# A change to a kernel

A Trainium2 kernel in raw Bass. Each change is traced through the code before it is run; then its result is given, and at the end why.

## The inputs

From the reference program:

~~~python
D_MODEL = 1024
BATCH = 1
SEQ = 512
DEPTH = 2
N_MIXERS = 2
N_LRU_LAYERS = (DEPTH + 1) // 2
N_FOX_LAYERS = DEPTH // 2
EPS = 1e-6
LRU_WIDTH = 1536
LRU_BLOCKS = 12
LRU_BLOCK_W = LRU_WIDTH // LRU_BLOCKS
CONV_WIDTH = 4
LRU_C = 8.0
FOX_HEADS = 16
FOX_HEAD_DIM = 64
FOX_WIDTH = FOX_HEADS * FOX_HEAD_DIM
Q_BLOCK = 128
NEG_INF = -1e30
D_CONV = D_MODEL
CONV_WIDTH_2 = 3
RET_HEADS = 4
RET_QK_DIM = 128
RET_V_DIM = 256
RET_QK = RET_HEADS * RET_QK_DIM
RET_V = RET_HEADS * RET_V_DIM
CHUNK = 128
ROPE_BASE = 10000.0
D_FF = 4 * D_MODEL
MAX_START = 1024
IN_SIZES = (D_CONV, D_CONV, D_CONV, RET_QK, RET_QK, RET_V, RET_V, D_MODEL, D_MODEL)
D_IN = 3 * D_CONV + 2 * RET_QK + 2 * RET_V + 2 * D_MODEL
_drawn_inputs = setup_inputs
def setup_inputs(seed=0):
    out = dict(first_inputs(seed))
    for name, value in second_inputs(seed + 1).items():
        if name != "x":
            out[name + "_2"] = value
    return out
def setup_inputs(seed=0):
    import zlib
    import numpy as np
    out = dict(_drawn_inputs(seed))
    spreads = {}
    factors = {'lru_ba': 8.0,
     'lru_bx': 8.0,
     'ret_norm_2': 7.135,
     'norm_final_2': 8.05,
     'norm_mlp_2': 3.457}
    for name, (base, spread) in spreads.items():
        noise = np.random.default_rng([zlib.crc32(name.encode()), seed]).standard_normal(out[name].shape)
        drawn = base * np.exp(spread * noise) if base else spread * noise
        out[name] = __import__('jax').numpy.asarray(drawn.astype(out[name].dtype))
    for name, factor in factors.items():
        out[name] = (out[name] * factor).astype(out[name].dtype)
    return out
~~~

## The kernel

This version passes the check below. Parts that the changes do not touch are left out, as marked.

~~~python
import math
from contextlib import ExitStack
import numpy as np
import concourse.bass as bass
from concourse import mybir
from concourse.alu_op_type import AluOpType as ALU
F32 = mybir.dt.float32
F32R = mybir.dt.float32r
BF16 = mybir.dt.bfloat16
I32 = mybir.dt.int32
ACT = mybir.ActivationFunctionType
AX_X = mybir.AxisListType.X
# ... lines 13 to 23 left out
HD = 64
# ... lines 25 to 34 left out
KT = 2
CW = KT * 512
RING = 4
# ... lines 38 to 59 left out
B11, T1, T2, B21, T3, B22, T4 = range(7)
SEVEN = (B11, T1, T2, B21, T3, B22, T4)
# ... lines 62 to 71 left out
def two_pi_parts():
    parts, rest = [], 2 * math.pi
    for _ in range(3):
        unit = 2.0 ** (math.floor(math.log2(rest)) - 7)
        parts.append(math.floor(rest / unit) * unit)
# ... lines 77 to 79 left out
    def __init__(self, kind, chunks=0, turns=0, incs=None, **args):
        self.kind, self.chunks, self.turns, self.args = kind, chunks, turns, args
# ... lines 82 to 84 left out
        self.name, self.value, self.body = name, value, body
# ... lines 86 to 126 left out
def schedule():
    def s(kind, chunks=0, turns=0, stats=False, **args):
# ... lines 129 to 155 left out
        return Step(kind, chunks, turns, incs, stats=stats, **args)
# ... lines 157 to 163 left out
    def last_product(chunks, k, gain, **args):
        first, second = norm(gain)
        return [s("residual", chunks, 1, k=k, j=0, **args), first,
                s("residual", chunks, 1, k=k, j=1, **args), second]
    def gates(n):
        at = {"b": n // 2, "half": n % 2}
# ... lines 170 to 183 left out
    for n, step in enumerate(lru):
# ... lines 185 to 201 left out
    scores = [s("ret_scores", 0, 1, hh=0), s("ret_scores", 0, 1, hh=1)]
    outs = [s("ret_out", 0, 1)]
    v, g_, gb, turn = s("v", 4, 1, to="ret"), s("g", 4, 1), s("gb", 4, 1), s("ret_turn", 0, 1)
    def retention(**args):
        return [s("enter"), Bind("half", 0, [s("qk", 4, 1, True), v, *scores, g_, *outs]),
                Bind("half", 1, [v]), Bind("half", 0, [turn]), Bind("half", 1, [s("qk", 4, 1), g_, *scores]),
                Bind("half", 0, [gb]), Bind("half", 1, [*outs, gb, turn]),
                Bind("half", 0, [s("mix", rest=True), s("ret_proj", 4, 1, led=True, **args)]), Bind("half", 1, [s("ret_proj", 4, 1)])]
    def rest():
        def both(**args):
            return [s("cc", 0, 1, seven=True, **args), s("cu", 0, 1, seven=True)]
        return [Bind("half", 0, [*both(mixing=True), s("ga", 0, 1, seven=True), s("cb", 4, 1, owing=True)]),
                Bind("half", 1, [*both(), s("cb", 4, 1), s("ga", 4, 1)]),
                s("merge", 4, 1, j=0), s("merge", 4, 1, j=1), *last_product(4, "m", "mlp"),
                Bind("quarter", 0, [*first_up(), *down(True)]),
                *(Bind("quarter", n, [*up(), *down()]) for n in range(1, QUARTERS - 1))]
    def last_quarter(*work):
        return Bind("quarter", QUARTERS - 1, [*up(), *work])
    first = Bind("layer", 0, [*retention(rescale=True), *rest(),
                              last_quarter(*last_product(4, "y", "next", scaled=True))])
    last = Bind("layer", 1, [*retention(), *rest(),
                             last_quarter(s("residual", 4, 1, k="y", j=0, scaled=True), s("squares"),
                                          s("residual", 4, 1, k="y", j=1, apart=True, scaled=True))])
    items = lru + fox + [first, last, s("final")]
    working = [step for step, _ in flat(items) if step.chunks]
    for step, after in zip(working, working[1:]):
        if step.args.get("seven"):
            after.args["led"] = True
            step.args["paired"] = bool(after.args.get("seven"))
    return items
def flat(items, env=None):
    for item in items:
        if isinstance(item, Bind):
            yield from flat(item.body, {**(env or {}), item.name: item.value})
        else:
            yield item, {**(env or {}), **item.args}
# ... lines 238 to 248 stand in the diff
            free[slot] = math.inf
            return slot
        steps = [(step.chunks, bool(step.args.get("seven"))) for step, _ in flat(items)]
        for chunks, seven in steps + [(AHEAD, False)]:
            if not seven:
                for _ in range(chunks):
                    self.operand.append((None, len(self.raw_slot), None))
                    free[load()] = len(self.operand)
# ... lines 257 to 264 stand in the diff
COUNTED = ("turn", "chunk", "used", "a_hi", "a_lo", "act_out", "vec", "stats", "sumsq_read", "halves", "seeds", "sums", "mixes")
def step_delta(step):
    out = {k: step.incs.get(k, 0) for k in COUNTED}
    out["turn"], out["chunk"] = step.turns, step.chunks
    out["used"] = step.chunks if step.args.get("part") == "open" else max(step.chunks - 1, 0)
    out["halves"] = step.kind == "last_head"
    return out
def delta(item):
    if isinstance(item, Step):
        return step_delta(item)
    total = {k: 0 for k in COUNTED}
    for x in item.body:
        for k, v in delta(x).items():
            total[k] += v
    return total
class Tally:
    def __init__(self):
        self.fixed = {k: 0 for k in COUNTED}
        self.loops = []
        self.mark = {}
        self.fresh_stats = False
        self.fresh_raw_sum = False
    def value(self, name, plus=0, times=1):
        return times * self.fixed[name] + plus
    def var(self, name):
        return next(v for n, v in reversed(self.loops) if n == name)
    def walk(self, items, emit):
        for item in items:
            if isinstance(item, Step):
                before = dict(self.fixed)
                emit(item)
                assert self.fixed == before
                for k, v in step_delta(item).items():
                    self.fixed[k] += v
                continue
            self.loops.append((item.name, item.value))
            self.walk(item.body, emit)
            self.loops.pop()
def build(nc, stream, xT, vecs, consts, positions, outT):
    steps = schedule()
    chunks = Chunks(steps)
    half_filled, first_chunk = set(), 0
    for item in steps:
        if isinstance(item, Step) and item.kind == "gates":
            half_filled.add(first_chunk)
        first_chunk += delta(item)["chunk"]
    assert stream.shape[0] == chunks.n_raw
    ctx = ExitStack()
    with ctx:
        def sb(name, shape, dt):
            return ctx.enter_context(nc.sbuf_tensor(name, shape, dt))
        def sem(name):
            return ctx.enter_context(nc.semaphore(name))
# ... lines 318 to 324 left out
        w_raw = sb("w_raw", [P, RING, CW], F32)
        w_hi = sb("w_hi", [P, RING, CW], F32R)
        w_lo = sb("w_lo", [P, RING, CW], F32R)
# ... lines 328 to 344 left out
        bank = [ctx.enter_context(nc.psum_tensor(f"bank{i}", [P, SEQ], F32)) for i in range(8)]
# ... lines 346 to 354 left out
        at = LT * SEQ + 4 * (SEQ + CONV1 - 1)
# ... lines 356 to 444 left out
            return last_two(hh)[:, at:at + n]
        def last_two(hh):
            if hh % 3 == 2:
                return fq[:, HEADS // 4 - 1, 0:3 * P]
            at = tri(2)[0]
            return other_t[:, at - SEQ:] if hh % 3 else own_t[:, at:]
        def turned_bank(j):
            return bank[4 + j] if j < 3 else bank[6][:, 2 * P:3 * P]
        def xc_slot(b, n):
            return 4 * b + n
        def tri(j):
            start = sum(SEQ - P * i for i in range(j))
            return start, SEQ - P * j
        inputs_in = sem("inputs_in")
        vecs_in = sem("vecs_in")
        raw_half = sem("raw_half")
        hi_half = sem("hi_half")
        lo_half = sem("lo_half")
        x_in = [sem(f"x_in{k}") for k in range(DT)]
        decay_in = sem("decay_in")
        raw_loaded = [sem(f"raw_loaded{i}") for i in range(RING)]
        hi_ready = sem("hi_ready")
        lo_ready = sem("lo_ready")
        chunk_used = sem("chunk_used")
        bank_ready = sem("bank_ready")
        evacuated = sem("evacuated")
        a_hi = sem("a_hi")
        a_lo = sem("a_lo")
        act_out = sem("act_out")
        vec = sem("vec")
        stats_ready = sem("stats_ready")
        sumsq_read = sem("sumsq_read")
        consts_ready = sem("consts_ready")
        rates_v = sem("rates_v")
        rates_a = sem("rates_a")
        norm_ready = sem("norm_ready")
# ... lines 481 to 486 stand in the diff
        mixed_lo = sem("mixed_lo")
        scores_ready = sem("scores_ready")
        max_ready = sem("max_ready")
        exp_ready = sem("exp_ready")
        probs_ready = sem("probs_ready")
        turned = sem("turned")
        turned_act = sem("turned_act")
        turned_vec = sem("turned_vec")
        o_ready = sem("o_ready")
        o_begun = sem("o_begun")
        o_copied = sem("o_copied")
        out_ready = sem("out_ready")
        stored = sem("stored")
        block = ctx.enter_context(nc.Block())
        def norm_banks(T):
            own = 4 * (T.fixed["turn"] % 2)
            return bank[own], bank[own + 1]
        def used_columns(T, n):
            return CW // 2 if T.fixed["chunk"] + n in half_filled else CW
        def wait(eng, s, value):
            if not isinstance(value, int) or value > 0:
                eng.wait_ge(s, value)
        @block.sync
        def _(sp):
            def load_x(k):
                sp.dma_start(x[:, k, :], xT[k * P:(k + 1) * P, :]).then_inc(x_in[k], 16)
            load_x(0)
            sp.dma_start(w_raw[:, 0, 0:CW // 2], stream[0, :, 0:CW // 2]).then_inc(raw_half, 16)
            load_x(1)
            sp.dma_start(w_raw[:, 0, CW // 2:CW], stream[0, :, CW // 2:CW]).then_inc(raw_loaded[0], 16)
            for c in range(1, RING):
                sp.dma_start(w_raw[:, c, :], stream[c, :, :]).then_inc(raw_loaded[c], 16)
                load_x(2 * c)
                load_x(2 * c + 1)
            sp.dma_start(pcol[:, :], consts[:, K_INVF:K_INVF + 2 + HEADS]).then_inc(inputs_in, 16)
            sp.dma_start(ident[:, :], consts[:, K_IDENT:K_IDENT + P]).then_inc(inputs_in, 16)
            sp.dma_start(junk[:, :], consts[:, K_MASK:K_MASK + P]).then_inc(inputs_in, 16)
# ... lines 524 to 529 stand in the diff
                sp.dma_start(outT[k * P:(k + 1) * P, :], x[:, k, :]).then_inc(stored, 16)
            sp.wait_ge(stored, 16 * DT)
        @block.gpsimd
        def _(pool):
            T = Tally()
            for item in steps:
                if isinstance(item, Step) and item.kind == "trig":
                    pool.wait_ge(o_copied, HEADS // 2)
                    pool.dma_start(decay, consts[:, K_DECAY:K_DECAY + RH * SEQ]
                                   .rearrange("p (a b) -> p a b", a=RH)).then_inc(decay_in, 16)
# ... lines 540 to 545 stand in the diff
            def begin_turn(plus=0):
                wait(pe, evacuated, T.value("turn", 4 * (plus - 1), 4))
                stats_bank_free()
                raw_sum_bank_free()
                return 4 * ((T.fixed["turn"] + plus) % 2)
            def stats_bank_free():
                if T.fresh_stats:
                    pe.wait_ge(sumsq_read, T.value("stats"))
                    T.fresh_stats = False
            def raw_sum_bank_free():
                if T.fresh_raw_sum:
                    pe.wait_ge(raw_sum_read, 1)
                    T.fresh_raw_sum = False
            def bank_free(step, n):
                if T.fixed["turn"] < 2:
                    return
                if T.fixed["turn"] - 2 in sevens:
                    pe.wait_ge(evacuated, T.value("turn", -4, 4))
                    return
                in_one_bank = step.kind == "fk" and T.fixed["turn"] == T.mark["forget"] + 2
                wait(pe, evacuated, T.value("turn", -4 if in_one_bank else n + 1 - 8, 4))
            def product(step, tile, ready=None, tokens_out=False):
                part = step.args.get("part")
                set_ = 4 * (T.fixed["turn"] % 2)
                k_at = KT * step.args.get("done", step.chunks if part == "close" else 0)
                for c in range(step.chunks):
                    slot = (T.fixed["chunk"] + c) % RING
                    if step.args["stats"] and c == step.chunks - 1:
                        statistics(4 - set_)
                        T.fresh_stats = True
                    if step.args.get("rescale") and c == step.chunks - 1:
                        wait(pe, evacuated, T.value("turn", 0, 4))
                        pe.matmul(bank[4 - set_ + 2][:, :], ones[:, :], raw_sum, start=True, stop=True)\
                            .then_inc(raw_sum_ready, 1)
                        T.fresh_raw_sum = True
                    leading = T.fixed["chunk"] == 0 and c == 0
                    if leading:
                        first_tile()
                    else:
                        pe.wait_ge(lo_ready, T.value("chunk", c + 1))
                    if step.args.get("apart") and c == step.chunks - 1:
                        bank_by_bank(slot, set_, [tile(k_at + KT * c + kt) for kt in range(KT)])
                        continue
                    for kt in range(KT):
                        k = k_at + KT * c + kt
                        if leading and kt == 0:
                            continue
                        if leading and kt == 1:
                            pe.wait_ge(lo_ready, 1)
# ... lines 595 to 597 left out
                        first = k == 0
                        last = part != "open" and c == step.chunks - 1 and kt == KT - 1
                        for n in range(4):
                            if first:
# ... lines 602 to 607 left out
                            if tokens_out:
# ... lines 609 to 611 left out
                                pe.matmul(out, a_h[:, t], w_h, start=first, stop=False)
                                pe.matmul(out, a_h[:, t], w_l, start=False, stop=False)
                                mm = pe.matmul(out, a_l[:, t], w_h, start=False, stop=last)
                            else:
                                w = slice(kt * 512 + n * P, kt * 512 + n * P + P)
                                pe.matmul(out, w_hi[:, slot, w], streamed(a_h), start=first, stop=False)
                                pe.matmul(out, w_hi[:, slot, w], streamed(a_l), start=False, stop=False)
                                mm = pe.matmul(out, w_lo[:, slot, w], streamed(a_h), start=False, stop=last)
                            if last:
# ... lines 621 to 626 left out
            def seven_products(step):
                set_ = begin_turn()
                sevens.add(T.fixed["turn"])
                first, lent, sum_, last = (bank[set_ + n] for n in range(4))
# ... lines 631 to 635 left out
                plan = ((first, of_quarter(0, early_t), True, 0, None), (lent, of_mixed(0), True, 0, 0),
                        (sum_, of_mixed(1), False, 1, 1), (first, of_quarter(1, early_t), False, 1, None),
                        (sum_, of_mixed(2), False, 3, 2), (last, of_mixed(3), False, 3, 3),
                        (sum_, of_quarter(1, late_t), False, 4, None))
                for place, (to, tile, fresh, seeds, mix) in enumerate(plan):
                    slot = (T.fixed["chunk"] + place) % RING
                    pe.wait_ge(lo_ready, T.value("chunk", place + 1))
# ... lines 643 to 657 left out
                    if place < len(plan) - 1:
# ... lines 659 to 674 left out
            def bank_by_bank(slot, set_, tiles):
                for n in range(4):
                    out = bank[set_ + n][:, :]
                    for kt, (a_h, a_l) in enumerate(tiles):
# ... lines 679 to 723 left out
            def gates(step):
                b, half = step.args["b"], step.args["half"]
                slot = T.fixed["chunk"] % RING
                set_ = begin_turn()
                pe.wait_ge(a_lo, T.mark["xc", b])
                pe.wait_ge(lo_ready, T.value("chunk", 1))
# ... lines 730 to 737 left out
            def of_y(step):
                first = step.args.get("j", 0) == 0
# ... lines 740 to 747 left out
                def ready(k):
# ... lines 749 to 752 left out
                    elif step.args.get("scaled") and first:
                        pe.wait_ge(a_lo, T.mark["up", k // 4] + k % 4 + 1)
                    elif first:
                        pe.wait_ge(a_lo, T.value("a_lo", k + 1 - n_k))
                def all_ready(k):
                    if first and k == 0:
# ... lines 759 to 761 left out
            def forget(step):
# ... lines 763 to 765 left out
                slot = T.fixed["chunk"] % RING
                pe.wait_ge(lo_ready, T.value("chunk", 1))
# ... lines 768 to 776 left out
            def attention(step):
# ... lines 778 to 808 left out
                def value(pair, j):
                    for hh in (2 * pair, 2 * pair + 1):
                        rows = slice(HD * (hh % 2), HD * (hh % 2) + HD)
                        mm = pe.matmul(bank[7][rows, P * j:SEQ], v_tok[:, j, hh * HD:hh * HD + HD],
                                       probs_t(hh, j), start=j == 0, stop=j == TT - 1)
                    return mm
# ... lines 815 to 828 left out
                if step.kind == "attention":
                    for hh in range(HEADS // 2 - 1):
# ... lines 831 to 833 left out
                        elif hh % 2 == 0:
                            first_values(hh // 2 - 1)
                        elif hh > 2:
# ... lines 837 to 881 left out
            def whole_norm(step):
                pe.wait_ge(evacuated, T.value("turn", -4, 4))
                sums, spread = norm_banks(T)
                parts = ((last_sq[:, 2, :], act_out, T.value("act_out", -1)), (sumsq[:, :], vec, T.value("vec")),
                         (last_sq[:, 3, :], act_out, T.value("act_out")))
                for i, (squares, made, count) in enumerate(parts):
                    pe.wait_ge(made, count)
                    for t in range(TT):
                        mm = pe.matmul(sums[:, t:t + 1], squares[:, t * P:t * P + P], ones[:, 0:1],
                                       start=i == 0 and t == 0, stop=i == 2, skip_group_check=True)
                mm.then_inc(norm_ready, 1)
                pe.wait_ge(vec, T.value("vec", 1))
                for t in range(TT):
                    mm = pe.transpose(spread[:, t * P:t * P + P], rms_col[:, t:t + 1].to_broadcast([P, P]), ident[:, :])
                mm.then_inc(norm_ready, 1)
            def nothing(step):
                pass
            def prep(step):
                pe.wait_ge(consts_ready, MEMSETS)
                for _ in range(WARM):
                    pe.matmul(bank[7][:, 0:P], ones[:, :], ones[:, :], start=True, stop=True)
            kinds = {"prep": prep, "norm": norm, "x": of_h, "gates": gates, "lru_gate": of_h,
                     "residual": of_y, "forget": forget, "fq": of_h, "fk": of_h, "v": of_h,
                     "first_head": attention, "attention": attention, "last_turn": attention,
                     "last_head": attention, "fox_gate": fox_gate, "fold": nothing, "trig": nothing,
                     "log_sig": nothing, "cumulate": nothing, "rates": nothing, "enter": enter, "gate_mul": gate_mul, "conv": conv,
                     "taps": nothing, "input_gate": nothing, "scan": nothing, "squares": nothing,
                     "qk": of_h, "ret_scores": ret_scores, "ret_out": ret_out, "ret_turn": ret_turn,
                     "g": of_h, "gb": of_h, "ret_proj": of_y, "cc": seven_products, "cu": seven_products, "cb": of_h,
                     "ga": ga, "merge": of_y, "up": up, "mix": mix, "final": whole_norm}
            T.walk(steps, lambda step: kinds[step.kind](step))
        def split_slots(T, step):
            for n in range(AHEAD + bool(step.args.get("led")), AHEAD + step.chunks):
                yield n, (T.fixed["chunk"] + n) % RING
        def up_pair(n, t):
            return up_t[:, n:n + 2, t].rearrange("p n (a b) -> p n a b", a=2)
        def bank_pair(row):
            return row.rearrange("p (n b a) -> p n a b", n=2, a=2)
# ... lines 920 to 927 stand in the diff
            return AHEAD, (T.fixed["chunk"] + AHEAD) % RING
        @block.scalar
        def _(act):
            T = Tally()
            A = nc.scalar
            part_before = [None]
            def round_ahead(n, slot):
                raw, made = raw_of(T, n)
# ... lines 936 to 942 stand in the diff
            def split_ahead(step):
                opened = part_before[0] == "open"
                if step.chunks:
                    part_before[0] = step.args.get("part")
                for n, slot in [next_slot(T)] if runs_ahead(step) else split_slots(T, step):
                    if n == RING - 1 and not opened:
                        wait(act, bank_ready, T.value("turn", 0, 4))
                    else:
                        act.wait_ge(chunk_used, T.value("used", n - RING + 1))
                    round_ahead(n, slot)
            owed = []
            def pay(count=None):
                for _ in range(len(owed) if count is None else min(count, len(owed))):
                    owed.pop(0)()
            def seven(step):
                part_before[0] = None
                set_ = 4 * (T.fixed["turn"] % 2)
                first, lent, sum_, last = (bank[set_ + n][:, :] for n in range(4))
                slot = 4 * step.args.get("j", 0)
                before, done = T.value("turn", 0, 4), T.value("turn", 4, 4)
                def products(n):
                    act.wait_ge(chunk_used, T.value("used", n))
                def ahead(n):
                    round_ahead(n, (T.fixed["chunk"] + n) % RING)
                def keep(out, src):
                    A.activation(out, src, ACT.Copy).then_inc(seeded, 1)
                def mixed_highs():
                    for n in (2, 3):
                        mixed_high(step, n, T.value("sums", step.incs["sums"]))
                def tiles_out(src, t):
                    if step.kind == "up":
                        return A.activation(up_pair(0, t), bank_pair(src), ACT.Relu)
                    if step.kind == "ga":
                        return A.activation(ga_pair(T.var("half"), 0, t), bank_pair(src), ACT.Copy)
                    return A.activation(z_pair(0, t), bank_pair(src), ACT.Copy)
                def first_out():
# ... lines 979 to 984 left out
                    tiles_out(first, slice(0, SEQ // 2)).then_inc(evacuated, 1)
# ... lines 986 to 989 left out
                keep(sum_, first)
                if step.kind == "up" and step.args.get("mixing"):
# ... lines 992 to 996 left out
                    keep(last, sum_)
# ... lines 998 to 1006 left out
                else:
# ... lines 1008 to 1015 left out
                    keep(last, sum_)
# ... lines 1017 to 1033 left out
                outs, made, next_slot_ = T.value("act_out"), T.value("vec"), (T.fixed["chunk"] + 10) % RING
                def last_highs():
                    for n in (2, 3):
                        act.wait_ge(vec, made + n + 1)
# ... lines 1038 to 1046 left out
                raw, combined_at = raw_of(T, 10)
                def next_chunk():
                    round_raw(raw, combined_at, next_slot_, slice(0, CW))
                ga_half = T.var("half") if step.kind == "ga" else None
                def sigmoids():
                    for n in range(4):
                        act.wait_ge(vec, made + 2 + n + 1)
# ... lines 1054 to 1129 left out
            def first_norm(step):
# ... lines 1131 to 1134 left out
                def chunk(c):
                    cols = slice(CW // 2 if c == 0 else 0, CW)
                    act.wait_ge(raw_loaded[c], 16)
                    A.activation(w_hi[:, c, cols], w_raw[:, c, cols], ACT.Copy).then_inc(hi_ready, 1)
                if step.args["part"] == 0:
                    h(0)
                    act.wait_ge(raw_half, 16)
                    A.activation(w_hi[:, 0, 0:CW // 2], w_raw[:, 0, 0:CW // 2], ACT.Copy).then_inc(hi_half, 1)
                    chunk(0)
                    h(1)
                    square(0, 0)
                    chunk(1)
# ... lines 1147 to 1150 left out
                    chunk(2)
# ... lines 1152 to 1179 left out
            def gates(step):
                first = 4 * step.args["b"] + 2 * step.args["half"]
                set_ = 4 * (T.fixed["turn"] % 2)
                for q in range(2):
                    for n, (to, bias) in enumerate(((g_r, V_BA), (g_i, V_BX))):
                        banks(2 * q + n)
                        A.activation(halves(to[:, q, :]), in_order(bank[set_ + 2 * q + n][:, :]), ACT.Sigmoid,
                                     bias=vec_t[:, bias + first + q:bias + first + q + 1]).then_inc(evacuated, 1)
                if "exps" in step.args:
                    exps(step, 1)
            def exps(step, turns=0):
                first = 2 * step.args["exps"]
                if first == 0:
                    act.wait_ge(rates_v, RATES_V)
                act.wait_ge(evacuated, T.value("turn", 4 * turns, 4))
                for to, scale, func in ((g_t, rate, ACT.Tanh), (g_d, rate_m2, ACT.Exp)):
                    for q in range(2):
                        A.activation(to[:, q, :], g_r[:, q, :], func, scale=scale[:, first + q:first + q + 1])\
# ... lines 1198 to 1205 left out
            def split_vec(tile, slot, first, count=4):
                for n in range(count):
                    act.wait_ge(vec, T.value("vec", first(n)))
# ... lines 1209 to 1218 left out
            def q_hi_parts(step):
                for n in range(4):
                    act.wait_ge(evacuated, T.value("turn", n + 1, 4))
                    for s, rows in enumerate((slice(0, HD), slice(HD, P))):
                        A.activation(q_parts[rows, 2 * n + s, :], fq[rows, n, :], ACT.Copy).then_inc(act_out, 1)
            def k_hi_parts(step):
                for n in range(4):
                    act.wait_ge(evacuated, T.value("turn", n + 1, 4))
                    for s, rows in enumerate((slice(0, HD), slice(HD, P))):
# ... lines 1228 to 1344 left out
            def cb_step(step):
# ... lines 1346 to 1350 left out
                owed.append(highs)
# ... lines 1352 to 1356 left out
            def up(step):
# ... lines 1358 to 1366 left out
                def highs_of_all():
                    for i, n in enumerate(PART_ORDER):
# ... lines 1369 to 1383 left out
                     "taps": taps, "conv": conv, "input_gate": input_gate, "squares": squares,
                     "forget": forget, "log_sig": log_sig, "cumulate": cumulate, "residual": residual,
                     "first_head": attention, "attention": attention, "last_turn": attention,
                     "fox_gate": fox_gate, "fq": q_hi_parts, "fk": k_hi_parts,
                     "fold": fold, "trig": trig, "qk": qk_step, "ret_out": ret_out,
                     "rates": rates, "gate_mul": gate_mul, "v": v_step,
                     "ret_turn": ret_turn, "g": g_step, "gb": gb_step, "ga": ga_step, "cb": cb_step,
                     "ret_scores": ret_scores, "ret_proj": ret_proj,
                     "merge": merge, "up": up, "mix": mix, "final": final}
            def emit(step):
                if step.args.get("seven"):
                    seven(step)
                    return
                split_ahead(step)
                if step.kind == "residual" and not step.args.get("apart"):
                    if step.args["stats"]:
                        join(step)
                        statistics(step)
                    return
                if step.kind == "cb":
                    cb_step(step)
                    return
                if step.kind in kinds and step.args.get("part") != "open":
                    join(step)
                    if step.args["stats"]:
                        statistics(step)
                    kinds[step.kind](step)
            T.walk(steps, emit)
        @block.vector
        def _(dve):
            T = Tally()
            V = nc.vector
            def split_ahead(step, which=slice(None)):
                for n, slot in [next_slot(T)] if runs_ahead(step) else list(split_slots(T, step))[which]:
                    remainder(n, slot)
            def remainder(n, slot):
                place, first, group = chunks.operand[T.fixed["chunk"] + n]
# ... lines 1421 to 1430 stand in the diff
                V.tensor_tensor(w_lo[:, slot, w], src[:, w], w_hi[:, slot, w].bitcast(F32),
                                ALU.subtract).then_inc(lo_ready, 1)
                if place == B11:
                    loaded(1)
# ... lines 1435 to 1445 stand in the diff
                    wait(dve, evacuated, T.value("turn", -4 if late else 0, 4))
                for s, name in ((vec, "vec"), (a_lo, "a_lo"), (act_out, "act_out"), (a_hi, "a_hi")):
                    wait(dve, s, T.value(name, -4 if step.kind == "conv" and name == "act_out" else 0))
            def banks(n, plus=0):
                dve.wait_ge(bank_ready, T.value("turn", 4 * plus + n + 1, 4))
            def got(n):
                dve.wait_ge(vec, T.value("vec", n))
            def read(n):
                dve.wait_ge(evacuated, T.value("turn", n + 1, 4))
            def acted(n):
                dve.wait_ge(act_out, T.value("act_out", n))
            def the_bank(n):
                return bank[4 * (T.fixed["turn"] % 2) + n]
            def product_bank(n):
                return in_order(the_bank(n)[:, :])
            def evacuate(tile):
                for n in range(4):
                    banks(n)
                    V.tensor_tensor(halves(tile(n)), product_bank(n), halves(rms[:, :]), ALU.mult).then_inc(evacuated, 1)
            def split_lo(tile, slot, count=4):
                for n in range(count):
                    dve.wait_ge(a_hi, T.value("a_hi", n + 1))
                    V.tensor_tensor(y_lo[:, slot(n), :], tile(n), y_hi[:, slot(n), :].bitcast(F32),
                                    ALU.subtract).then_inc(a_lo, 1)
            def statistics(step):
                dve.wait_ge(sumsq_read, T.value("stats", 1))
                V.reciprocal(rms[:, :], rms[:, :]).then_inc(vec, 1)
                if step.kind not in TOKEN_COLUMNS:
                    got(1)
                    return
                for t in range(TT):
                    got(1 + t)
                    V.tensor_tensor_reduce(junk[:, :], rms[:, t * P:t * P + P], ident[:, :], 1.0, 0.0,
                                           ALU.mult, ALU.add, rms_col[:, t:t + 1]).then_inc(vec, 1)
                got(1 + TT)
            def prep(step):
                V.memset(ones_b[:, :], 1.0).then_inc(consts_ready, 1)
# ... lines 1483 to 1486 left out
            def first_norm(step):
# ... lines 1488 to 1491 left out
                def chunk(c):
                    cols = slice(CW // 2 if c == 0 else 0, CW)
                    dve.wait_ge(hi_ready, c + 1)
                    V.tensor_tensor(w_lo[:, c, cols], w_raw[:, c, cols], w_hi[:, c, cols].bitcast(F32),
                                    ALU.subtract).then_inc(lo_ready, 1)
                if step.args["part"] == 0:
                    h(0)
                    dve.wait_ge(hi_half, 1)
                    V.tensor_tensor(w_lo[:, 0, 0:CW // 2], w_raw[:, 0, 0:CW // 2], w_hi[:, 0, 0:CW // 2].bitcast(F32),
                                    ALU.subtract).then_inc(lo_half, 1)
                    chunk(0)
                    h(1)
                    add(0)
                    chunk(1)
# ... lines 1506 to 1509 left out
                    chunk(2)
# ... lines 1511 to 1549 left out
            def lo_of_h(k, i, gain):
                dve.wait_ge(a_hi, T.value("a_hi", i + 1))
                V.scalar_tensor_tensor(out=h_lo[:, k, :], in0=x[:, k, :], scalar=gain,
                                       in1=h_hi[:, k, :].bitcast(F32), op0=ALU.mult,
                                       op1=ALU.subtract).then_inc(a_lo, 1)
            def add_square(k, square, last):
# ... lines 1556 to 1558 left out
                else:
                    got(last)
# ... lines 1561 to 1594 left out
            def input_gate(step):
# ... lines 1596 to 1600 left out
                V.scalar_tensor_tensor(out=g_t, in0=g_r, scalar=2.0, in1=g_r, op0=ALU.subtract,
# ... lines 1602 to 1695 left out
            def cumulate(step):
# ... lines 1697 to 1706 left out
                for r in range(PARTS):
                    if r:
                        link(V.tensor_tensor(ft(0), ft(0), cum_part(r - 1), ALU.subtract))
# ... lines 1710 to 1715 left out
            def fq_step(step):
# ... lines 1717 to 1720 left out
                for hh in range(HEADS // 2):
                    rows, other = own_rows(hh)
                    acted(hh + 1)
                    V.tensor_tensor(q_parts[other, hh, :], fq[rows, hh // 2, :], q_parts[rows, hh, :].bitcast(F32),
                                    ALU.subtract).then_inc(vec, 1)
            def fk_step(step):
                evacuate(lambda n: fk[:, n, :])
                for hh in range(HEADS // 2):
                    rows, other = own_rows(hh)
                    acted(2 * hh + 2)
                    for to in (rows, other):
                        V.tensor_tensor(k_lo[to, hh, :], fk[rows, hh // 2, :], k_hi[rows, hh, :].bitcast(F32),
                                        ALU.subtract).then_inc(vec, 1)
            def own_rows(hh):
                first, second = slice(0, HD), slice(HD, P)
                return (second, first) if hh % 2 else (first, second)
# ... lines 1737 to 1788 left out
            def fold(step):
                for i in range(DT // 2):
                    k = step.args["part"] * DT // 2 + i
                    lo_of_h(k, i, fold_h[:, k:k + 1])
                    for n, (to, square) in enumerate(((sumsq[:, :], xsq), (raw_sum, raw_sq))):
# ... lines 1794 to 1810 left out
            def trig(step):
# ... lines 1812 to 1820 left out
                def reduce(out, quarter):
                    link(V.tensor_scalar(k_t, angle, 1 / (2 * math.pi), quarter, ALU.mult, ALU.add))
                    link(V.tensor_scalar(k_t, k_t, MAGIC, None, ALU.add))
                    link(V.tensor_scalar(k_t, k_t, MAGIC, None, ALU.subtract))
                    for n, part in enumerate(two_pi_parts()):
# ... lines 1826 to 1839 left out
            def qk_step(step):
# ... lines 1841 to 1851 left out
                for n in range(4):
                    dve.wait_ge(a_hi, T.value("a_hi", n + 1))
                    V.tensor_tensor(qk_lo[:, n, :], qk[:, n, :], qk_hi[:, n, :].bitcast(F32), ALU.subtract)\
                        .then_inc(a_lo, 1)
            def ret_scores(step):
# ... lines 1857 to 1864 left out
                for j in range(TT):
                    at, n = tri(j)
                    dve.wait_ge(a_hi, T.value("a_hi", j + 1))
                    V.tensor_tensor(st_lo[:, hh, at:at + n], st[:, hh, at:at + n],
                                    st_hi[hh][:, at:at + n].bitcast(F32), ALU.subtract).then_inc(a_lo, 1)
            def v_step(step):
                if step.args["to"] == "fox":
                    return
                for t in range(TT):
                    dve.wait_ge(a_hi, T.value("a_hi", t + 1))
                    V.scalar_tensor_tensor(out=rv_lo[:, t, :], in0=the_bank(t)[:, :], scalar=rms_col[:, t:t + 1],
                                           in1=rv_hi[:, t, :].bitcast(F32), op0=ALU.mult,
                                           op1=ALU.subtract).then_inc(evacuated, 1)
            def ret_out(step):
                both = [(t, hh) for t in range(TT) for hh in range(2)]
                for n, (t, hh) in enumerate(both):
# ... lines 1881 to 1886 left out
                V.tensor_tensor(diff, parts[:, :, 1], parts[:, :, 4], ALU.subtract).then_inc(vec, 1)
# ... lines 1888 to 1899 left out
                for n, (t, hh) in enumerate(both):
                    out = V.tensor_scalar(halves(st[:, hh, t * RV:t * RV + RV]),
                                          in_order(the_bank(t)[:, hh * RV:hh * RV + RV]),
                                          small[:, 56 + n:57 + n], small[:, 72 + n:73 + n],
                                          ALU.subtract, ALU.mult)
# ... lines 1905 to 1938 left out
            def cb_step(step):
# ... lines 1940 to 1964 left out
                for chunk in ahead[1:]:
                    remainder(*chunk)
# ... lines 1967 to 1971 left out
                def lows():
                    for n in range(4):
                        dve.wait_ge(a_hi, highs + n + 1)
                        V.tensor_tensor(y_lo[:, half * 4 + n, :], tiles[n], y_hi[:, half * 4 + n, :].bitcast(F32),
                                        ALU.subtract).then_inc(a_lo, 1)
                owed.append(lows)
# ... lines 1978 to 1992 left out
            def sums_of(n, step):
                after = {0: 0, 1: 4, 2: 0, 3: 8}[n]
                for k in range(DT // 2):
                    far, op = {0: (4, ALU.add), 1: (0, ALU.subtract), 2: (0, ALU.subtract), 3: (4, ALU.add)}[n]
# ... lines 1997 to 2000 left out
                    elif after:
# ... lines 2002 to 2004 left out
            def mixed_low(step, n, sums, highs):
                dve.wait_ge(summed, sums)
                dve.wait_ge(mixed_hi, highs)
                V.tensor_tensor(mixed_part(step, 1, n), mixed_sum(step, n).rearrange("p (a b) -> p a b", a=DT // 2),
                                mixed_part(step, 0, n).bitcast(F32), ALU.subtract).then_inc(mixed_lo, 1)
# ... lines 2010 to 2027 left out
            def seven(step):
                first, sum_, last = (bank_pair(the_bank(n)[:, :]) for n in (0, 2, 3))
# ... lines 2030 to 2033 left out
                def ahead(n):
                    remainder(n, (T.fixed["chunk"] + n) % RING)
                def low(n, count):
                    dve.wait_ge(a_hi, highs + count)
                    V.tensor_tensor(y_lo[:, slot + n, :], up_t[:, n, :], y_hi[:, slot + n, :].bitcast(F32),
                                    ALU.subtract).then_inc(a_lo, 1)
# ... lines 2040 to 2075 left out
                if kind == "cu":
                    dve.wait_ge(chunk_used, T.value("used", 4))
                    V.tensor_tensor(z_pair(0, early_t), first, z_pair(0, early_t), ALU.mult).then_inc(evacuated, 1)
# ... lines 2079 to 2087 left out
                V.tensor_tensor(out(early_t), last, kept_lent, ALU.add).then_inc(vec, 1)
# ... lines 2089 to 2127 left out
            def up(step):
                highs, slot = T.value("a_hi"), 4 * step.args["j"]
                def lows_of_all():
                    for i, n in enumerate(PART_ORDER):
                        dve.wait_ge(a_hi, highs + i + 1)
                        V.tensor_tensor(y_lo[:, slot + n, :], up_t[:, n, :], y_hi[:, slot + n, :].bitcast(F32),
                                        ALU.subtract).then_inc(a_lo, 1)
                owed.append(lows_of_all)
# ... lines 2136 to 2165 left out
def order_of_weights(lru_w_in, lru_wa, lru_wx, lru_w_out, fox_w_in, fox_w_out, w_in, w_conv_out,
                     w_ret_out, w_o, w_up, w_down):
    def group(w, columns, rows=None):
# ... lines 2169 to 2177 left out
    for step, args in flat(schedule()):
# ... lines 2179 to 2186 left out
        if kind == "x":
            out.append(group(lru_w_in, [(512 * b, 512)], rows))
        elif kind == "gates":
            blocks = slice(4 * b + 2 * half, 4 * b + 2 * half + 2)
            both = np.concatenate([lru_wa[blocks], lru_wx[blocks]])
            out.append(np.zeros((1, P, CW), np.float32))
            out[-1][0, :, 0:4 * P] = both.transpose(1, 0, 2).reshape(P, 4 * P)
        elif kind == "lru_gate":
            out.append(group(lru_w_in, [(LRU_W + 512 * b, 512)], rows))
        elif kind == "residual" and args["k"] == "lru":
            out.append(group(lru_w_out, [(512 * j, 512)], rows or slice(512 * b, 512 * b + 512)))
        elif kind == "residual" and "layer" not in args:
            out.append(group(fox_w_out, [(512 * j, 512)], rows))
        elif kind == "residual" and args["k"] == "m":
            out.append(group(w_o[layer], [(512 * j, 512)]))
        elif kind == "residual":
            q = args["quarter"]
            rows = np.concatenate([np.arange(P) + 1024 * q + P * k for k in Y_ORDER])
            out.append(group(w_down[layer], [(512 * j, 512)], rows))
        elif kind == "forget":
# ... lines 2207 to 2209 left out
            out.append(w.reshape(DT, P, P).transpose(1, 0, 2).reshape(1, P, CW))
        elif kind in ("fq", "fk", "fox_gate") or (kind == "v" and "layer" not in args):
            at = {"fq": 0, "fk": D, "v": 2 * D, "fox_gate": 3 * D}[kind]
            out.append(group(fox_w_in, [(at + 512 * half, 512)], rows))
            if kind == "v":
                out[-1] = stored_by_halves(out[-1])
        elif kind == "qk":
            out.append(group(w_in[layer], [(CQ + 256 * half, 256), (CK + 256 * half, 256)]))
        elif kind in ("v", "g", "gb", "cc", "cu", "cb", "ga"):
            at = {"v": CV, "g": CG, "gb": CGB, "cc": CC, "cu": CU, "cb": CB, "ga": CGA}[kind] + 512 * half
            out.append(quarters(w_in[layer][:, at:at + 512]) if args.get("seven") else group(w_in[layer], [(at, 512)]))
            if kind == "v":
                out[-1] = stored_by_halves(out[-1])
        elif kind == "ret_proj":
            out.append(group(w_ret_out[layer], [(512 * half, 512)]))
        elif kind == "merge":
            out.append(group(w_conv_out[layer], [(512 * j, 512)]))
        elif kind == "up":
            at = 1024 * args["quarter"] + 512 * j
            out.append(quarters(w_up[layer][:, at:at + 512]) if args.get("seven") else group(w_up[layer], [(at, 512)]))
    out.append(np.zeros((AHEAD, P, CW), np.float32))
# ... lines 2231 to 2248 left out
def kernel(**inputs):
# ... lines 2250 to 2259 left out
    for i in range(LAYERS):
        vecs.append(columns(a["norm_mix_2"][i], a["norm_mlp_2"][i], *a["conv_w_2"][i], a["ret_norm_2"][i]))
    vecs.append(columns(a["norm_final_2"]))
# ... lines 2263 to 2279 left out
~~~

## The check

Each version is built for the chip and then run in the instruction-level simulator with its race detector on. The run must end, and the outputs must be finite and agree with the reference within bounds. A version can fail by a data race, a semaphore race, a deadlock, NaN or inf, wrong values, a read of memory that it has not written, or a refusal by the build. The simulator fills memory that was never written with NaN and refuses most reads of bytes that still belong to an earlier tile.

## Change 1, to the kernel above

~~~diff
--- before.py
+++ after.py
@@ -238,11 +238,13 @@
 class Chunks:
     def __init__(self, items):
         self.operand, self.groups, raw = [], 0, 0
-        self.raw_slot, self.raw_loads, self.raw_free = [], [], []
+        self.raw_slot, self.raw_loads, self.raw_free, self.raw_pooled = [], [], [], []
+        pooled = [0] * RING
         free, loads = [0] * RING, [0] * RING
         def load():
             slot = free.index(min(free))
             self.raw_free.append(free[slot])
+            self.raw_pooled.append(pooled[slot])
             self.raw_slot.append(slot)
             loads[slot] += 1
             self.raw_loads.append(loads[slot])
@@ -257,8 +259,9 @@
                 continue
             first, done = len(self.raw_slot), len(self.operand)
             slots = [load() for _ in range(4)]
-            for slot, last in zip(slots, (T4, T3, B22, T3)):
+            for slot, last in zip(slots, (T4, T3, B22, B21)):
                 free[slot] = done + last + 1
+            pooled[slots[3]] = 2 * self.groups + 2
             self.operand += [(place, first, self.groups) for place in SEVEN]
             self.groups += 1
         self.n_raw = len(self.raw_slot)
@@ -481,6 +484,7 @@
         raw_sum_ready = sem("raw_sum_ready")
         raw_sum_read = sem("raw_sum_read")
         combined = sem("combined")
+        pooled = sem("pooled")
         seeded = sem("seeded")
         summed = sem("summed")
         mixed_hi = sem("mixed_hi")
@@ -524,6 +528,8 @@
             for c in range(RING, chunks.n_raw):
                 slot = chunks.raw_slot[c]
                 sp.wait_ge(lo_ready, chunks.raw_free[c])
+                if chunks.raw_pooled[c]:
+                    sp.wait_ge(pooled, chunks.raw_pooled[c])
                 sp.dma_start(w_raw[:, slot, :], stream[c, :, :]).then_inc(raw_loaded[slot], 16)
             for k in range(DT):
                 sp.wait_ge(out_ready, k + 1)
@@ -540,6 +546,19 @@
                     pool.dma_start(sin_t.bitcast(I32), positions.partition_broadcast(P)).then_inc(decay_in, 16)
                 for k, v in delta(item).items():
                     T.fixed[k] += v
+            for n, (place, first, group) in enumerate(chunks.operand):
+                if place != T2:
+                    continue
+                raw = [w_raw[:, chunks.raw_slot[first + i], :] for i in range(4)]
+                def loaded(i):
+                    pool.wait_ge(raw_loaded[chunks.raw_slot[first + i]], 16 * chunks.raw_loads[first + i])
+                loaded(1)
+                loaded(2)
+                pool.wait_ge(combined, 2 * group + 1)
+                nc.gpsimd.tensor_tensor(raw[1], raw[2], raw[1], ALU.subtract).then_inc(pooled, 1)
+                loaded(3)
+                pool.wait_ge(lo_ready, n + 1)
+                nc.gpsimd.tensor_tensor(raw[0], raw[0], raw[3], ALU.add).then_inc(pooled, 1)
         @block.tensor
         def _(pe):
             T = Tally()
@@ -920,8 +939,8 @@
         def raw_of(T, n):
             place, raw, group = chunks.operand[T.fixed["chunk"] + n]
             at = {None: 0, B11: 0, T1: 0, T2: 0, B21: 3, T3: 1, B22: 2, T4: 0}[place]
-            made = {T1: 1, T3: 2, T2: 3, T4: 4}.get(place)
-            return raw + at, made and 4 * group + made
+            made = {T1: (combined, 1), T2: (combined, 2), T3: (pooled, 1), T4: (pooled, 2)}.get(place)
+            return raw + at, made and (made[0], 2 * group + made[1])
         def runs_ahead(step):
             return step.args.get("beside") or step.args.get("ahead") or step.kind == "mix"
         def next_slot(T):
@@ -936,7 +955,7 @@
                 round_raw(raw, made, slot, slice(0, used_columns(T, n)))
             def round_raw(raw, made, slot, w):
                 if made:
-                    act.wait_ge(combined, made)
+                    act.wait_ge(*made)
                 else:
                     act.wait_ge(raw_loaded[chunks.raw_slot[raw]], 16 * chunks.raw_loads[raw])
                 A.activation(w_hi[:, slot, w], w_raw[:, chunks.raw_slot[raw], w], ACT.Copy).then_inc(hi_ready, 1)
@@ -1421,10 +1440,6 @@
                 raw = [w_raw[:, chunks.raw_slot[first + i], :] for i in range(1 if place is None else 4)]
                 def loaded(i):
                     dve.wait_ge(raw_loaded[chunks.raw_slot[first + i]], 16 * chunks.raw_loads[first + i])
-                if place == T1:
-                    loaded(2)
-                    dve.wait_ge(combined, 4 * group + 1)
-                    V.tensor_tensor(raw[1], raw[2], raw[1], ALU.subtract).then_inc(combined, 1)
                 w = slice(0, used_columns(T, n))
                 src = raw[{B21: 3, T3: 1, B22: 2}.get(place, 0)]
                 dve.wait_ge(hi_ready, T.value("chunk", n + 1))
@@ -1435,11 +1450,9 @@
                     dve.wait_ge(lo_ready, T.value("chunk", n + 1))
                     V.tensor_tensor(raw[0], raw[1], raw[0], ALU.subtract).then_inc(combined, 1)
                 elif place == T1:
+                    loaded(2)
                     dve.wait_ge(lo_ready, T.value("chunk", n + 1))
                     V.tensor_tensor(raw[0], raw[0], raw[2], ALU.subtract).then_inc(combined, 1)
-                elif place == B21:
-                    dve.wait_ge(lo_ready, T.value("chunk", n))
-                    V.tensor_tensor(raw[0], raw[0], raw[3], ALU.add).then_inc(combined, 1)
             def join(step):
                 late = step.args.get("beside") or step.kind in ("taps", "norm", "squares", "fold", "final")
                 if T.fixed["turn"] > 0:
~~~

### Trace

1. Hunks, in order.
   - `Chunks.__init__`: adds the lists `raw_pooled` and `pooled`, with one append per load.
   - Group branch: the slot of raw 3 is released at `B21` instead of `T3`, and `pooled[slots[3]] = 2 * self.groups + 2`.
   - New semaphore `pooled`.
   - SP loop: an extra wait on `pooled` before a reload.
   - GpSimd block: a loop over `chunks.operand` with two `tensor_tensor` per group on `w_raw`.
   - `raw_of`: returns a (semaphore, value) pair, at two counts per group.
   - `round_raw`: `act.wait_ge(*made)`.
   - `remainder` on VectorE: drops the T3 combination and the T4 combination, and moves `loaded(2)` down.

2. Counts of `combined`. Before, a group made four increments: one at B11, two at T1, one at B21. Now B11 and T1 make one each, so group g ends at 2g+2. `raw_of` gives T1 `(combined, 1)` and T2 `(combined, 2)`, so for g=0 the waits are 1 and 2, for g=5 they are 11 and 12. GpSimd makes two increments of `pooled`: T3 waits for 2g+1, T4 for 2g+2. The GpSimd wait `pool.wait_ge(combined, 2 * group + 1)` names the B11 combination. All agree. Each semaphore has one incrementing engine, and the values only rise.

3. Values. Group contents in order: raw0=T1 is `raw[1] - raw[0]`; T3 is `raw[2] - raw[1]` into raw1; T2 is `raw[0] - raw[2]` into raw0; T4 is `raw[0] + raw[3]` into raw0. The formulas moved to GpSimd are letter for letter the removed ones. T3 still reads raw1 as loaded, because only T3 writes raw1. T4 still reads raw0 as T2.

4. First GpSimd instruction, write of raw1. Who else touches raw1? VectorE reads it in `V.tensor_tensor(raw[0], raw[1], raw[0], ...)`, whose completion is the increment 2g+1 that GpSimd waits for. ScalarE reads raw1 as T3 only after `pooled` 2g+1, and VectorE's T3 remainder follows that rounding by `hi_ready`. Its inputs: `loaded(1)` and `loaded(2)` stand in front on the GpSimd queue. raw2 is read by VectorE at the same time for T2, a read against a read. Closed by the wait on `combined`.

5. Second GpSimd instruction, write of raw0. Can it overwrite T2 while T2 is still split? The wait is `lo_ready >= n + 1`, with n the index of T2 in `operand`. `remainder` raises `lo_ready` once per operand, and `T.value("chunk", n + 1)` counts the same index plus one. In `first_norm`, chunk 0 raises `lo_ready` once; its first half goes to `lo_half`. So n+1 is T2's own low part. With the first group at operand index 100, for instance, T2 is n=102, the wait 103. That low part followed T2's `hi_ready`, so ScalarE's read is done too. T2's own write precedes, since ScalarE waited for `combined` 2g+2 before rounding. `loaded(3)` covers raw3. Closed.

6. T4 read. ScalarE waits for `pooled` 2g+2; VectorE's remainder of T4 waits for `hi_ready` behind that. The chain from GpSimd's write to both readers is whole, though VectorE has no direct wait on `pooled`.

7. VectorE without the removed waits. At T1, the wait on `combined` 4g+1 guarded the removed raw1 write. Does the T1 remainder still see raw0 as combined? It waits for `hi_ready` n+1, and ScalarE waited for `combined` 2g+1 first. The T2 combination then waits for `loaded(2)` and for T1's `lo_ready`, so raw2 is present and T1's low read is over. At B21, the wait on `lo_ready` n guarded only the moved write. The Trainium skill's page on VectorE warns that same-engine read after write needs a semaphore; these pairs have one through ScalarE.

8. Slot release. With release indices `(T4, T3, B22, B21)` the four values are done+7, done+5, done+6, done+4.
   - raw0: T4's low at done+7 comes after GpSimd's T4 write by step 6.
   - raw1: T3's low at done+5 comes after `pooled` 2g+1.
   - raw2: GpSimd reads it in its first instruction. The release count done+6 exceeds T3's done+5, which already follows `pooled` 2g+1. Closed.
   - raw3: VectorE's and ScalarE's last read is B21, at done+4. GpSimd's read in T4 is not implied by that count. The SP line `sp.wait_ge(pooled, chunks.raw_pooled[c])` with 2g+2 covers it.

9. Is `raw_pooled` attached to the right load? `load()` appends `pooled[slot]` when the slot is taken, and the assignment comes after the four loads of the group. The four slots are distinct because each taken slot is set to `math.inf` and RING is 4. `pooled[slots[3]]` uses `self.groups` before it is raised, giving 2g+2. The next occupant of that slot gets this value. Later ones repeat it or take a higher one, and repeats are already met. The value 0 for early loads skips the wait.

10. New load order. Formerly raw1 and raw3 tied at done+5; now raw3's slot is taken first at done+4. Example: slots 0,1,2,3 hold raw 0..3; the next group's loads go to slots 3,1,2,0. All users of the reordered loads index through `raw_slot` and `raw_loads`. SP's waits for that group are 4,5,6,7 past done, while its B11 needs low part done+8 and the others later. No load waits for an operand that needs it.

11. Deadlock through GpSimd? Its queue first holds the trig item's wait for `o_copied` and its DMAs, which belong to work before the layers; seven groups come only in the layers. In group g, GpSimd waits for B11's combination, then raw3's load, then T2's low part. None of these needs T3 or T4: operand order is B11, T1, T2, B21, T3, B22, T4. SP's load of the next group waits for `pooled` 2g+2, but raw3 of group g was issued earlier on SP. The last group behaves the same, and the AHEAD zero chunks wait on `lo_ready` counts that the ordinary chunks after it deliver. No cycle.

12. Does a later load raise `raw_loaded` during a GpSimd wait? The slot of raw1 reloads only after T3's low, of raw2 after B22's, of raw3 after `pooled` 2g+2, so each GpSimd `loaded` wait is already passed. Each slot still has its own `raw_loaded` semaphore with one DMA in flight on it; the Trainium skill's DMA page asks for one semaphore per in-flight slot.

13. Operand legality. `w_raw` is F32 in SBUF, `[P, CW]` slices, and the Trainium skill's GPSIMD page lists `tensor_tensor` add there; no PSUM operand. Its warning on consecutive Pool instructions concerns partitions that a different core wrote; both instructions stay within partitions, and the first writes raw1 while the second touches raw0 and raw3. Port sharing with VectorE costs time only. `pooled` is one more semaphore.

14. Callers of `raw_of`. `round_ahead` and `next_chunk` in `seven` pass the pair on to `round_raw`. Ordinary chunks have `made` None, and `made and (...)` stays None without touching `group`. Some of `seven` is left out; nothing printed does arithmetic on the pair.

15. Weighing. No fault appeared. The riskiest new access is GpSimd's read of raw3 for T4, now later than the release count done+4 allows; `sp.wait_ge(pooled, chunks.raw_pooled[c])` closes it. Next is the raw0 overwrite, closed by `pool.wait_ge(lo_ready, n + 1)`. The forecast is a clean run with the same values.

Verdict before the run: it passes the check (chance of passing: 91 in 100).

### Result

The version passed the check. It also gave the right result on a Trainium2 chip.

## Why change 1 passed

A near version failed with a data race:

~~~text
RaceCondition: Single-core race (core 0)
WRITE(w_raw) without proper synchronization with prior op READ(w_raw) which is Pool instruction #9, but this WRITE is only synchronized with Pool instructions through #8. The current op is SDMA packets on HWDGE queue of SP (qSPDynamicHW) engines 0,1,2,3,4,5,6,7,8,9,10,11,12,13,14,15 (#140 on engine 0).
Prior Instruction I-875 :  PL TensorTensor wait:S[lo_ready]>=126 out=[dt.float32@w_raw_set+3072:[[4096, 128], [1, 1024]]] in=[dt.float32@w_raw_set+3072:[[4096, 128], [1, 1024]], dt.float32@w_raw_set+2048:[[4096, 128], [1, 1024]]] op=AluOpType.add  update:S[pooled]++1
[cut]
~~~

From that version to this one:

~~~diff
--- before.py
+++ after.py
@@ -239,9 +239,11 @@
     def __init__(self, items):
         self.operand, self.groups, raw = [], 0, 0
-        self.raw_slot, self.raw_loads, self.raw_free = [], [], []
+        self.raw_slot, self.raw_loads, self.raw_free, self.raw_pooled = [], [], [], []
+        pooled = [0] * RING
         free, loads = [0] * RING, [0] * RING
         def load():
             slot = free.index(min(free))
             self.raw_free.append(free[slot])
+            self.raw_pooled.append(pooled[slot])
             self.raw_slot.append(slot)
             loads[slot] += 1
@@ -258,6 +260,7 @@
             first, done = len(self.raw_slot), len(self.operand)
             slots = [load() for _ in range(4)]
-            for slot, last in zip(slots, (T4, T3, B22, T3)):
+            for slot, last in zip(slots, (T4, T3, B22, B21)):
                 free[slot] = done + last + 1
+            pooled[slots[3]] = 2 * self.groups + 2
             self.operand += [(place, first, self.groups) for place in SEVEN]
             self.groups += 1
@@ -526,4 +529,6 @@
                 slot = chunks.raw_slot[c]
                 sp.wait_ge(lo_ready, chunks.raw_free[c])
+                if chunks.raw_pooled[c]:
+                    sp.wait_ge(pooled, chunks.raw_pooled[c])
                 sp.dma_start(w_raw[:, slot, :], stream[c, :, :]).then_inc(raw_loaded[slot], 16)
             for k in range(DT):
~~~

Moving the T4 combination to GpSimd adds a reader of raw 3 outside the VectorE queue: `nc.gpsimd.tensor_tensor(raw[0], raw[0], raw[3], ALU.add)`. The danger is SP reloading raw 3's slot before that read ends. The new release count, B21's low part at done+4, says nothing about it. What protects it is `pooled[slots[3]] = 2 * self.groups + 2`, waited on in `sp.wait_ge(pooled, chunks.raw_pooled[c])`.

The near version lacked both and released the slot at T3, done+5. The message's prior op is the T4 add, with `wait:S[lo_ready]>=126`. So T2 is operand 125, done is 123, and the reload could start at `lo_ready` 128. T3's low part follows the T3 subtraction on GpSimd through `pooled` 2g+1 and `hi_ready`, which fits "only synchronized with Pool instructions through #8". It does not follow #9.

The add reads offsets 3072 (raw 0) and 2048 (raw 3). Raw 0's slot waits for T4, count 130, behind the add, so the overwritten slot is likely 2, raw 3. The DMA's destination is cut off.

The rule comes from the message: a write must be synchronised with the earlier read. The code shows which semaphore value does that.

The trace in hindsight. Step 8 decided it: raw 3's GpSimd read "is not implied by that count", and the `pooled` wait covers it. Step 9 confirmed that the value 2g+2 reaches the slot's next load.



The pass settles, for the simulated run, the deadlock question of step 11 and the operand legality of step 13. Step 13 cited the Trainium skill's GPSIMD page for the add only; the subtraction was accepted by the build. Step 14 rested partly on left-out lines of `seven`. The correct result on the chip is a separate observation.

To carry over. When a read of a DMA-filled slot moves to another engine, check that the slot's reload waits on a count that this engine's last read itself raises or is known to precede. A count that only covers its earlier instruction is not enough.
